# A change to a kernel

A Trainium2 kernel in Tile. Each change is traced through the code before it is run; then its result is given, and at the end why.

## The inputs

From the reference program:

~~~python
D_MODEL = 1024
BATCH = 1
SEQ = 2048
DEPTH = 1
D_CONV = 1024
CONV_WIDTH = 31
RWKV_HEAD = 64
RWKV_HEADS = D_MODEL // RWKV_HEAD
D_RWKV = RWKV_HEADS * RWKV_HEAD
DECAY_LORA = 64
AAA_LORA = 64
TS_WIDTH = 3 * D_RWKV + DECAY_LORA + AAA_LORA
SPLITS = (D_CONV, 2 * D_CONV, 3 * D_CONV, 3 * D_CONV + TS_WIDTH, 3 * D_CONV + TS_WIDTH + D_RWKV, 3 * D_CONV + TS_WIDTH + D_RWKV + D_MODEL)
D_IN = 3 * D_CONV + TS_WIDTH + D_RWKV + 2 * D_MODEL
RWKV_SPLITS = (D_RWKV, 2 * D_RWKV, 3 * D_RWKV, 3 * D_RWKV + DECAY_LORA)
RMS_EPS = 1e-6
LN_EPS = 1e-5
GN_EPS = 64e-5
L2_EPS = 1e-12
kernel_name = 'hybrid_conformer_conv_rwkv7_adaln'
_drawn_inputs = setup_inputs
def setup_inputs(seed: int = 0) -> dict:
    key = jax.random.key(seed)
    ks = jax.random.split(key, 24)
    f32 = jnp.float32
    nrm = lambda k, shape, s: jax.random.normal(k, shape, f32) * s
    L = DEPTH
    return {
        'x': nrm(ks[0], (BATCH, SEQ, D_MODEL), 1.0),
        'c': nrm(ks[1], (BATCH, D_MODEL), 1.0),
        'ada_w': nrm(ks[2], (L, D_MODEL, 3 * D_MODEL), 0.5 * D_MODEL ** -0.5),
        'ada_b': nrm(ks[3], (L, 3 * D_MODEL), 0.01),
        'norm_g': 1.0 + nrm(ks[4], (L, D_MODEL), 0.1),
        'w_in': nrm(ks[5], (L, D_MODEL, D_IN), D_MODEL ** -0.5),
        'conv_k': nrm(ks[6], (L, CONV_WIDTH, D_CONV), CONV_WIDTH ** -0.5),
        'conv_b': nrm(ks[7], (L, D_CONV), 0.01),
        'conv_ln_g': 1.0 + nrm(ks[8], (L, D_CONV), 0.1),
        'conv_ln_b': nrm(ks[9], (L, D_CONV), 0.01),
        'w_conv_out': nrm(ks[10], (L, D_CONV, D_MODEL), D_CONV ** -0.5),
        'rwkv_mu': jax.random.uniform(ks[11], (L, TS_WIDTH), f32, 0.0, 1.0),
        'rwkv_w0': jax.random.uniform(ks[12], (L, D_RWKV), f32, -6.0, -1.0),
        'rwkv_w2': nrm(ks[13], (L, DECAY_LORA, D_RWKV), 0.1 * DECAY_LORA ** -0.5),
        'rwkv_a0': nrm(ks[14], (L, D_RWKV), 0.1),
        'rwkv_a2': nrm(ks[15], (L, AAA_LORA, D_RWKV), 0.5 * AAA_LORA ** -0.5),
        'rwkv_k_k': 0.85 + nrm(ks[16], (L, D_RWKV), 0.05),
        'rwkv_k_a': 1.0 + nrm(ks[17], (L, D_RWKV), 0.05),
        'rwkv_r_k': nrm(ks[18], (L, RWKV_HEADS, RWKV_HEAD), 0.1),
        'rwkv_gn_g': 1.0 + nrm(ks[19], (L, D_RWKV), 0.1),
        'rwkv_gn_b': nrm(ks[20], (L, D_RWKV), 0.01),
        'w_rwkv_out': nrm(ks[21], (L, D_RWKV, D_MODEL), D_RWKV ** -0.5),
        'w_out': nrm(ks[22], (L, D_MODEL, D_MODEL), D_MODEL ** -0.5),
        'final_g': 1.0 + nrm(ks[23], (D_MODEL,), 0.1),
    }
def setup_inputs(seed=0):
    import zlib
    import numpy as np
    out = dict(_drawn_inputs(seed))
    spreads = {}
    factors = {'ada_b': 8.0,
     'conv_b': 8.0,
     'conv_ln_g': 7.354,
     'conv_ln_b': 64.0,
     'rwkv_w2': 8.0,
     'rwkv_a0': 8.0,
     'rwkv_k_k': 5.188,
     'rwkv_k_a': 5.671,
     'rwkv_gn_g': 5.049,
     'rwkv_gn_b': 64.0}
    for name, (base, spread) in spreads.items():
        noise = np.random.default_rng([zlib.crc32(name.encode()), seed]).standard_normal(out[name].shape)
        drawn = base * np.exp(spread * noise) if base else spread * noise
        out[name] = __import__('jax').numpy.asarray(drawn.astype(out[name].dtype))
    for name, factor in factors.items():
        out[name] = (out[name] * factor).astype(out[name].dtype)
    return out
~~~

## The kernel

This version passes the check below. Parts that the changes do not touch are left out, as marked.

~~~python
import math
from contextlib import ExitStack, nullcontext
import concourse.bass as bass
import concourse.tile as tile
from concourse import mybir
from concourse.masks import make_identity
from concourse._compat import with_exitstack
F32 = mybir.dt.float32
F32R = mybir.dt.float32r
I32 = mybir.dt.int32
AF = mybir.ActivationFunctionType
ALU = mybir.AluOpType
AX = mybir.AxisListType
PSUM = bass.MemoryType.PSUM
DRAM = bass.MemoryType.DRAM
P = 128
D = 1024
KT = D // P
TB = 512
NTT = TB // P
CH = 64
NCH = TB // CH
# ... lines 23 to 25 left out
RMS_EPS, LN_EPS, GN_EPS, L2_EPS = 1e-6, 1e-5, 64e-5, 1e-12
# ... lines 27 to 37 left out
TRE = 1
MS = 1
WB = 6
LDB = 8
SLACK = 2.0
LEND = 1
LATE_W = ((), (1, 1, 2, 2), (1, 1, 2, 2), (0, 0, 0, 0))
NWX, NRAW, NRAWX, NLD, LDQ, POOLW, PRE = 4, 4, 2, 4, 4.0, 0.0, ()
KEPT = ("in",)
# ... lines 47 to 53 stand in the diff
AHEAD = 0.7
BANKS = {"aux": 2, "late": 1, "xo": 2}
# ... lines 56 to 63 stand in the diff
        ("rwkv_mu", 25), ("rwkv_w0", 8), ("rwkv_a0", 8), ("rwkv_k_k", 8), ("rwkv_k_a", 8),
        ("rwkv_gn_g", 8), ("rwkv_gn_b", 8), ("rwkv_r_k", 8)]
VOFF, _o = {}, 0
for _n, _w in VECS:
    VOFF[_n] = (_o, _w)
    _o += _w
NV = _o
@with_exitstack
def hybrid_block(ctx: ExitStack, tc: tile.TileContext, x, vecs, convk, w2a2, final_g, ada, w_in, w_co, w_ro, w_o, crow, out,
                 seq=2048, groups=(0, 1, 2, 3), phase2=True, dbg=None):
    NB = seq // TB
# ... lines 75 to 91 left out
    lanes = [0.0] * LANES
    SLOW = {"dA": 0.2, "dT": 0.79, "La": 1.03, "dn": 0.19, "As": 0.18}
    FREE = {"DVE": 0.085, "ACT": 0.1, "POOL": 0.045}
    rows = {}
    def note(name, op, out, ins, extra=0.0, wide=()):
# ... lines 97 to 123 left out
        elif name == "SP":
            t = max(t, lanes[0])
            vt["SP"] = t + 0.45 + (0.2 if k_[:2] in ("dT", "La", "dn") else 0.0)
            vt["DMA"] = max(vt["DMA"], t) + SLOW.get(k_[:2], size(out) * out.shape[0] * 4 / DMA_RATE)
            end = vt["DMA"] + (LOAD if on_chip(out) else STORE)
            lanes.append(end)
            del lanes[0]
        else:
# ... lines 132 to 136 left out
            elif name == "DVE":
# ... lines 138 to 141 left out
                elif op == "reciprocal":
# ... lines 143 to 163 left out
    class Lane:
        def __init__(self, eng, name):
            self.eng, self.name = eng, name
        def __getattr__(self, op):
            f = getattr(self.eng, op)
            def call(*a, **k):
# ... lines 170 to 176 left out
                note(self.name, op, out_, ins_, 0.12 if acc_ is not None else 0.0, wide_)
                if acc_ is not None:
# ... lines 179 to 192 left out
    def poll():
        go = True
        while go:
            go = False
            for t in tasks:
                w = t.when()
                if w is not None and w <= now[0]:
# ... lines 200 to 206 left out
    def until(pred):
        poll()
        while not pred():
            ws = [w for w in (t.when() for t in tasks) if w is not None and w > now[0]]
# ... lines 211 to 216 left out
        at = now[0] + us
        return lambda: at
    def ok(*aps):
        ks = [key(a) for a in aps]
        return lambda: max(ready[q] for q in ks)
# ... lines 222 to 226 left out
    def when(f):
        return lambda: 0.0 if f() else None
    def bank(tag, n=1):
        def f():
            for t_, past in tags.items():
                if t_.startswith(tag + "_"):
# ... lines 233 to 242 left out
    def burst(*ws):
        w = both(*ws)
        def f():
            r = w()
            if r is None:
# ... lines 248 to 250 left out
    def joining(*ws):
        w = both(*ws)
        def f():
            r = w()
            return r if r is None else r + lag[0] + (JOIN if chains[0] and not kind[0] else 0.0)
# ... lines 256 to 267 left out
    class Slots(Ring):
# ... lines 269 to 272 left out
        def take(self, name):
            self.free.remove(min(self.free))
            slot = self.slots.pop(0)
# ... lines 276 to 278 left out
        def give(self, *ts):
            Ring.give(self, *ts)
            self.slots.extend(self.held.pop(key(t)) for t in ts)
# ... lines 282 to 285 left out
    dp = ctx.enter_context(tc.tile_pool(name="dp", bufs=1, space=DRAM))
    xT_dram = [dp.tile([P, KT, TB], F32, name=f"xT{b}", tag=f"xT{b}") for b in range(NB)]
    def scratch(n):
        return [[dp.tile([P, TB], F32, name=f"{n}{b}_{j}", tag=f"{n}{b}_{j}") for j in range(KT)] for b in range(NB)]
# ... lines 290 to 292 left out
    rl_d = dp.tile([P, TB], F32, name="rl_d", tag="rl_d")
    grow_d = dp.tile([D], F32, name="grow_d", tag="grow_d")
# ... lines 295 to 297 left out
    def vc(name, j=None):
        o, w = VOFF[name]
        return v[:, o:o + w] if j is None else v[:, o + j:o + j + 1]
# ... lines 301 to 305 left out
    def rsteps(y, x_, t, eng=None):
# ... lines 307 to 309 left out
        for _ in range(3):
# ... lines 311 to 316 left out
    def rsqrt(y, x_, pool, eng, t=None):
        if t is None:
            t = pool.tile(list(x_.shape), F32, name="rs_t", tag="rs_t")
        for _ in rsteps(y, x_, t, eng):
            pass
    def root(y, x_, t):
        nc.vector.tensor_scalar(out=y.bitcast(I32), in0=x_.bitcast(I32), scalar1=-0.5, scalar2=float(0x5F3759DF),
                                op0=ALU.mult, op1=ALU.add)
        for _ in range(3):
# ... lines 326 to 328 left out
    def flat(ap):
        return ap.rearrange("p a b -> p (a b)")
# ... lines 331 to 334 left out
    def slices(t_):
        cells_[t_.tensor.name] = math.prod(t_.shape[1:])
        t_ = flat(t_) if len(t_.shape) == 3 else t_
# ... lines 338 to 341 left out
    class Cells(Ring):
# ... lines 343 to 349 left out
        give = add
        def room(self, n=1):
            return lambda: sorted(c_[0] for c_ in self.cells)[n - 1] if len(self.cells) >= n else None
        def take(self):
            n = min(range(len(self.cells)), key=lambda i: self.cells[i][0])
            return self.cells.pop(n)[1]
    raws = Cells()
    raws.all = []
# ... lines 358 to 363 left out
    def combos(mat, u):
# ... lines 365 to 367 left out
        def kept_(i, n):
            return dp.tile([P, TB], F32R if n == "wl" else F32, name=f"{n}_{mat}{i}_{u}", tag=f"{n}_{mat}{i}_{u}")
        def part(i, t, store=True):
# ... lines 371 to 374 left out
            if mat in PRE:
                yield used_up(lo)
                nc.scalar.copy(lo.bitcast(F32R), t)
# ... lines 378 to 382 left out
        def scaled(t, i=None):
# ... lines 384 to 387 left out
            if i is not None:
                yield from part(i, t, mat == "o")
        def row(half):
            nc.sync.dma_start(gr, grow_d[half * TB:half * TB + TB].unsqueeze(0).broadcast_to([P, TB]))
        gr = lo = None
        held = [n_ for n_, c_ in (("w_a", True), ("w_b", True), ("w_c", True), ("w_lo", mat in PRE), ("w_gr", mat == "o")) if c_]
        yield hx.room(len(held), 1)
        held = {n_: hx.take(n_) for n_ in held}
        t0, t1, t2 = [held[n_] for n_ in ("w_a", "w_b", "w_c")]
        lo, gr = held.get("w_lo"), held.get("w_gr")
        if gr is not None:
# ... lines 399 to 406 left out
        if gr is not None:
# ... lines 408 to 424 left out
    def mm3k(ps, w, a, k, only=None):
# ... lines 426 to 428 left out
        for t, (ww, aa) in enumerate(((whi, ahi), (whi, alo), (wlo, ahi))):
            for q in range(ms if only in (None, t) else 0):
                qs = slice(q * NS, q * NS + NS)
                nc.tensor.matmul(ps[:, qs], ww[:, k, :], aa[k][:, qs], start=(k == 0 and t == 0 and q == 0),
                                 stop=(k == KT - 1 and t == 2 and q == ms - 1), skip_group_check=ms > 1)
# ... lines 434 to 444 left out
    class Load:
# ... lines 446 to 450 left out
        def steps(self):
            if len(self.src) == 3:
# ... lines 453 to 460 left out
                slot_ = wr.held.pop(key(t_))
# ... lines 462 to 465 left out
                if back is not None:
                    nc.sync.dma_start(lo.bitcast(F32), back.bitcast(F32))
                yield ok(raw)
                nc.scalar.copy(hi, raw)
                if back is None:
# ... lines 471 to 475 left out
                if back is None and self.src in plan:
                    i_ = "_".join(str(k) for k in self.src)
                    wlow[self.src] = dp.tile([P, TB], F32R, name=f"wl_{i_}", tag=f"wl_{i_}")
# ... lines 479 to 484 left out
            if back is not None:
# ... lines 486 to 491 left out
            if self.prior is not None:
                yield when(lambda: self.prior.hl is not None)
# ... lines 494 to 498 left out
            nc.scalar.copy(hi, st)
# ... lines 500 to 504 left out
            if name in KEPT:
                i = "_".join(str(k) for k in (n if isinstance(n, tuple) else (n,)))
                back = [dp.tile([P, KT, P], F32R, name=f"k{p_}_{name}{i}", tag=f"k{p_}_{name}{i}") for p_ in "hl"]
# ... lines 508 to 517 left out
    def ahead():
        while plan and len(loads) < (depth[0] if len(plan[0]) == 3 else 3):
            loads.append(Load(plan.pop(0)))
    def project(a, src):
        ahead()
        w = loads.pop(0)
# ... lines 524 to 547 left out
    l3 = ctx.enter_context(tc.tile_pool(name="l3", bufs=3))
    c1 = late.enter_context(tc.tile_pool(name="c1", bufs=1))
    lt = late.enter_context(tc.tile_pool(name="lt", bufs=2))
# ... lines 551 to 553 left out
    e1 = ctx.enter_context(tc.tile_pool(name="e1", bufs=1, side="right"))
    xp = ctx.enter_context(tc.tile_pool(name="xp", bufs=HXB, side="right"))
    hp = ctx.enter_context(tc.tile_pool(name="hp", bufs=1, side="right"))
    e2 = ctx.enter_context(tc.tile_pool(name="e2", bufs=2, side="right"))
    pa = ctx.enter_context(tc.tile_pool(name="pa", bufs=PAB, space=PSUM))
    ab = vc("ada_b")
    bones = c1.tile([P, P], F32R, name="bones")
    bf = lt.tile([P, P], F32, name="bf", tag="oc", bufs=OCB)
# ... lines 562 to 564 left out
    nc.vector.tensor_copy(bones, bf)
# ... lines 566 to 574 left out
    m64 = lt.tile([64, 2, CH], F32, name="m64", tag="oc", bufs=OCB)
# ... lines 576 to 579 left out
    for q_, i in ((0, 0), (1, 1), (2, 1), (3, 0)):
        nc.vector.tensor_copy(maskA[0:64, q_, :], m64[:, i, :])
# ... lines 582 to 595 left out
    t2r = Ring(T2B, lambda name: e2.tile([P, TB], F32, name=name, tag="t2", bufs=T2B))
    wr = Slots([lambda name: whl.tile([P, KT, P], F32R, name=name, tag="w", bufs=WB)] * WB)
    def xnorm(b, tts):
        held = []
        for tt in tts:
            t0 = b * TB + tt * P
# ... lines 602 to 604 left out
            for half in range(2):
                xt = hx.take("xt")
                nc.sync.dma_start(xt, x[t0:t0 + P, half * TB:half * TB + TB])
                xh.append(xt)
            xq = hx.take("xsq")
            for half in range(2):
                yield ok(xh[half])
                nc.scalar.activation(xq, xh[half], AF.Square, accum_out=ss[:, half:half + 1])
# ... lines 613 to 622 left out
            held.append((tt, xh))
        for tt, xh in held:
            for kh in range(2):
# ... lines 626 to 637 left out
                nc.sync.dma_start(xT_dram[b][:, kh * 4:kh * 4 + 4, tt * P:(tt + 1) * P], xo)
                hx.give(xf)
    def hsplit(h, k, src):
        hi = hp.tile([P, TB], F32R, name="h_hi", tag="h_hi", bufs=HB)
        lo = hp.tile([P, TB], F32R, name="h_lo", tag="h_lo", bufs=HB)
        with tc.high_priority(HP):
            nc.scalar.copy(hi, src)
# ... lines 645 to 647 left out
    def hload(src, hfs, b=0):
        yield when(lambda: normed[0] >= b)
        for k in range(KT):
# ... lines 651 to 653 left out
            else:
                yield when(lambda: pairs_[-1].done)
                hf = e1.tile([P, TB], F32, name="hf", tag="sq")
# ... lines 657 to 664 left out
    def hprep0():
        srow = l3.tile([P, D], F32, name="srow", tag="KR", bufs=KRB)
        stmp = l3.tile([P, D], F32, name="stmp", tag="KR", bufs=KRB)
        nc.sync.dma_start(srow, crow.unsqueeze(0).broadcast_to([P, D]))
# ... lines 669 to 674 left out
        mod = lt.tile([P, 24], F32, name="mod", tag="rn")
# ... lines 676 to 696 left out
        def wsplit():
# ... lines 698 to 700 left out
            else:
                hi = l3.tile([P, KT, P], F32R, name="w_f", tag="tk", bufs=TKB)
                lo = (l3.tile([P, KT, P], F32R, name="w_f", tag="tk", bufs=TKB) if i == 2 else
                      lt.tile([P, KT, P], F32R, name="w_f", tag="La", bufs=1))
            nc.scalar.copy(hi, wst[i])
# ... lines 706 to 708 left out
        def wkeep(i):
            back = kept[("in", tiles_[i])] = [dp.tile([P, KT, P], F32R, name=f"k{p_}_in{tiles_[i]}",
# ... lines 711 to 713 left out
        ss = e2.tile([P, 5, NTT], F32, name="ss0", tag="ss0", bufs=1)
        s2, ss, rs, rt = ss[:, 0:2, :], ss[:, 2, :], ss[:, 3, :], ss[:, 4, :]
        sq_ = [hx0("xsq0") for _ in range(2)]
        for tt in range(NTT // 2):
            for half in range(2):
                hs = slice(half * TB, half * TB + TB)
                nc.scalar.activation(sq_[0], xs[tt][:, hs], AF.Square, accum_out=s2[:, half, tt:tt + 1])
                xd = xs[tt + 2][:, hs]
                nc.vector.scalar_tensor_tensor(out=sq_[1], in0=xd, scalar=1.0, in1=xd, op0=ALU.mult, op1=ALU.mult,
                                               accum_out=s2[:, half, tt + 2:tt + 3])
# ... lines 724 to 727 left out
        dg = e2.tile([P, NTT, P], F32, name="dg", tag="yj", bufs=1)
        for tt in range(NTT):
            nc.scalar.mul(dg[:, tt, :], ident, rs[:, tt:tt + 1])
# ... lines 731 to 733 left out
        def turned(k):
            pt = (pl, pc)[k % 2].tile([P, NTT, P], F32, name="ps_x", tag=("late", "acc")[k % 2])
            for tt in range(NTT):
                nc.tensor.matmul(pt[:, tt, :], xs[tt][:, k * P:(k + 1) * P], dg[:, tt, :], start=(tt == 0),
                                 stop=(tt == NTT - 1), skip_group_check=True)
# ... lines 739 to 754 left out
        for k in range(KT):
# ... lines 756 to 760 left out
            if k + 4 == KT:
                for _ in range(2):
                    loads.append(Load(plan.pop(0), False))
                    next_.append(loads[-1].steps())
                    for _ in range(2):
# ... lines 766 to 773 left out
            nc.scalar.activation(hf, flat(hp_[k]), AF.Identity, scale=g_col[:, ks], bias=shift_col[:, ks])
# ... lines 775 to 804 left out
        return t_.rearrange("p c (f t) -> p c f t", t=CH)[:, :, 0::3, :]
    def inner(t_):
        return t_[:, :, CH:3 * CH]
    def prow(e):
        return slice(64, 128) if e == 0 else slice(0, 64)
    def vrow(e):
        return slice(0, 64) if e == 0 else slice(64, 128)
    kcol, rcol = prow, vrow
    locked = [False]
    def free():
# ... lines 815 to 824 stand in the diff
        yield ok(wl)
# ... lines 826 to 831 stand in the diff
        pw = pa.tile([P, TB], F32, name="aux", tag="aux")
        nc.tensor.matmul(pw, wl[:, 0, :], lora[0], start=True, stop=False)
        nc.tensor.matmul(pw, wlo[:, 0, :], lora[0], start=False, stop=True)
        M = e1.tile([P, TB], F32, name="M", tag="M")
        nc.scalar.activation(M, pw, AF.Tanh, scale=0.5, bias=w0h[:, pr:pr + 1])
        pq = pa.tile([P, TB], F32, name="aux", tag="aux")
        nc.tensor.matmul(pq, wl[:, 1, :], lora[1], start=True, stop=False)
        nc.tensor.matmul(pq, wlo[:, 1, :], lora[1], start=False, stop=True)
        ta = e1.tile([P, TB], F32, name="ta", tag="ta", bufs=1)
        nc.scalar.activation(ta, pq, AF.Tanh, scale=0.5, bias=a0h[:, pr:pr + 1])
        E1 = e1.tile([P, NCH, CH + 1], F32, name="E1", tag="E1", bufs=1)
# ... lines 843 to 849 left out
        E2 = e1.tile([P, TB], F32, name="E2", tag="E2")
# ... lines 851 to 854 left out
        yield when(lambda: G.prior is None or G.prior.chained)
        pe = l3.tile([P, NCH], F32, name="pe", tag="pe", bufs=4)
        nc.gpsimd.tensor_copy(pe, E1[:, :, CH])
        Asb = l3.tile([P, 2, NCH, P], F32, name="As", tag="As", bufs=ASB)
        G.As.append(Asb)
        KR = l3.tile([P, NCH // 2, 4 * CH], F32, name="KR", tag="KR", bufs=KRB)
        BK = l3.tile([P, NCH // 2, 4 * CH], F32, name="BK", tag="BK", bufs=BKB)
        k4 = k.rearrange("p (c e t) -> p c e t", e=2, t=CH)
        E1x = E1[:, :, 0:CH].rearrange("p (c e) t -> p c e t", e=2)
        E1i = E1[:, :, 1:].rearrange("p (c e) t -> p c e t", e=2)
        E24 = E2.rearrange("p (c e t) -> p c e t", e=2, t=CH)
        sq = e1.tile([P, TB], F32, name="sq", tag="sq")
        nc.scalar.activation(sq, k, AF.Square, scale=vc("rwkv_k_k", pr))
        for e in range(2):
            nc.vector.scalar_tensor_tensor(out=KR[:, :, CH * (1 + e):CH * (2 + e)], in0=k4[:, :, e, :],
# ... lines 870 to 881 stand in the diff
        nc.vector.scalar_tensor_tensor(out=inner(BK), in0=y.rearrange("p (c n) -> p c n", n=2 * CH),
                                       scalar=hkk[:, pr:pr + 1], in1=E2.rearrange("p (c n) -> p c n", n=2 * CH),
                                       op0=ALU.mult, op1=ALU.mult)
        yield ok(y)
        nc.scalar.activation(ta, ta, AF.Identity, scale=hka[:, pr:pr + 1], bias=ka1[:, pr:pr + 1])
        yield ok(ta)
        nc.gpsimd.tensor_tensor(out=ta, in0=ta, in1=k, op=ALU.mult)
        ta4 = ta.rearrange("p (c e t) -> p c e t", e=2, t=CH)
        nc.gpsimd.tensor_tensor(out=outer(BK), in0=ta4, in1=E24, op=ALU.mult)
# ... lines 891 to 895 left out
        rk = e1.tile([P, TB], F32, name="rk", tag=RKT)
        nc.vector.scalar_tensor_tensor(out=rk, in0=r, scalar=hrk[:, pr:pr + 1], in1=ta, op0=ALU.mult, op1=ALU.mult)
        rh = e1.tile([P, TB], F32R, name="rh", tag=RHT)
        yield ok(rk)
        nc.scalar.copy(rh, rk)
        yield ok(rh)
        rlo = e1.tile([P, TB], F32R, name="s_lo", tag="E2")
        nc.gpsimd.tensor_tensor(out=rlo, in0=rk, in1=rh.bitcast(F32), op=ALU.subtract)
        for c4 in range(NCH // 4):
            yield joining(ok(BK, KR), free, bank("aux", 2))
            pA = [pa.tile([P, 2, 256], F32, name="aux", tag="aux") for _ in range(2)]
            for c in range(4):
                cc, e = (c4 * 4 + c) // 2, c % 2
                es = slice(e * 128, e * 128 + 128)
                for hh in range(2):
                    hs = slice(64 * hh, 64 * hh + 64)
                    nc.tensor.matmul(pA[hh][:, c // 2, es], BK[hs, cc, es], KR[hs, cc, es],
                                     start=(c == 0), stop=(c == 3), skip_group_check=True)
            for hh in range(2):
                nc.vector.tensor_tensor(
                    out=Asb[:, hh, c4 * 4:c4 * 4 + 4, :].rearrange("p (a e) n -> p a (e n)", e=2),
                    in0=pA[hh], in1=flat(maskA).unsqueeze(1).broadcast_to([P, 2, 256]), op=ALU.mult)
        G.tri += 1
        tk = l3.tile([P, NCH, P], F32, name="tk", tag="tk", bufs=TKB)
        for c4 in range(NCH // 4):
# ... lines 921 to 925 left out
            nc.scalar.copy(tk[:, c4 * 4:c4 * 4 + 4, :], pt)
        yield burst(ok(rlo), free, bank("aux"))
        pb = pa.tile([P, TB], F32, name="aux", tag="aux")
        nc.tensor.matmul(pb, bones, rh, start=True, stop=False)
        nc.tensor.matmul(pb, bones, rlo, start=False, stop=True)
        nc.scalar.copy(rk, pb)
        yield when(lambda: "v" in box and (G.prior is None or G.prior.normed))
        if q_ == 0:
            G.uv = l3.tile([P, NCH, 2, P], F32, name="uv", tag="uv", bufs=2)
        uv = G.uv
# ... lines 936 to 938 left out
        for tt in range(NTT):
            nc.tensor.transpose(pv[:, tt, :], vv[:, tt * P:(tt + 1) * P], ident)
        for e in range(2):
            nc.scalar.copy(uv[vrow(e), e::2, q_, :], pv[vrow(e)])
        G.R[q_].update(KR=KR, tk=tk, pe=pe)
        G.pairs += 1
        yield ok(uv, rk)
        nc.gpsimd.tensor_tensor(out=vv, in0=rk, in1=vv, op=ALU.mult)
        yield ok(vv)
        nc.sync.dma_start(bv_dram[b][pr], vv)
# ... lines 949 to 957 stand in the diff
        return t_.rearrange("p h c t -> p (h c) t")
    def group(G, before):
        g, b, As, R = G.g, G.b, G.As, G.R
        yield when(lambda: G.tri == 2)
        yield ok(*As)
        dA = dp.tile([2, 2, NCH // 2, 2, 2, 32, 32], F32, name="dA", tag="dA", bufs=2)
        dT = dp.tile([32, 2, 2, NCH // 2, 2, 2, 32], F32, name="dT", tag="dT", bufs=2)
        for q in range(2):
            for e in range(2):
                p0 = 64 - 64 * e
                for bk in range(2):
                    sl = slice(p0 + 32 * bk, p0 + 32 * bk + 32)
                    nc.sync.dma_start(dA[q, :, :, e, bk].rearrange("h c s t -> s (h c) t"), heads(As[q])[sl, e::2, sl])
        if (b, g) == (NB - 1, 3):
            La = l3.tile([P, 32, 32], F32, name="La", tag="BK", bufs=BKB)
        else:
            yield when(lambda: before is None or before.merged)
            La = lt.tile([P, 32, 32], F32, name="La", tag="La", bufs=1)
# ... lines 976 to 990 stand in the diff
            nc.gpsimd.tensor_copy(TTf[sl, half::34], dn[sl, half::2])
        yield ok(La)
        nc.vector.tensor_tensor(out=La, in0=La, in1=dn.unsqueeze(1).broadcast_to([P, 32, 32]), op=ALU.mult)
        tmp = lt.tile([P, 16, 32], F32, name="itmp", tag="i2")
        yield ok(La, TT)
        for j in range(31):
            yield idle("POOL", 0.5)
            ni, nt = j // 2 + 1, 31 - j
            nc.gpsimd.tensor_tensor(out=tmp[:, :ni, :nt], in0=La[:, j:j + 1, j + 1:].broadcast_to([P, ni, nt]),
                                    in1=TT[:, :ni, j:j + 1].broadcast_to([P, ni, nt]), op=ALU.mult)
            nc.gpsimd.tensor_tensor(out=TT[:, :ni, j + 1:], in0=TT[:, :ni, j + 1:], in1=tmp[:, :ni, :nt],
                                    op=ALU.add)
        dTl = dT.rearrange("(i w) q h c e k t -> w (q h c e k) i t", w=2)
# ... lines 1004 to 1009 stand in the diff
                p0 = 64 - 64 * e
                for bk in range(2):
                    sl = slice(p0 + 32 * bk, p0 + 32 * bk + 32)
                    nc.sync.dma_start(heads(As[q])[sl, e::2, sl], dT[:, q, :, :, e, bk, :].rearrange("i h c t -> i (h c) t"))
                yield idle("SP", 0.1)
        yield when(lambda: G.pairs == 2 and (before is None or before.chained))
        uv = G.uv
        yield ok(*As)
        Tn = lt.tile([P, 2, 2, NCH // 2, CH], F32, name="Tn", tag="La", bufs=1)
        Qs = lt.tile([P, 2, 2, NCH // 2, 32], F32, name="Qs", tag="i2")
# ... lines 1020 to 1024 left out
        every = [(q, hh, c) for q in range(2) for hh in range(2) for c in range(NCH // 2)]
        nc.gpsimd.memset(Tn[:, :, :, :, right], 0.0)
        for b_, col in ((0, left), (1, right)):
# ... lines 1028 to 1031 left out
            if b_ == 0:
# ... lines 1033 to 1035 left out
                pq = [p_.tile([P, 2, 2, NCH // 2, 32], F32, name=n_, tag=n_) for p_, n_ in ((pl, "late"), (pa, "aux"))]
                for n in range(32):
                    e, (q, hh, c) = n % 2, every[n // 2]
                    lo_, hi_ = quarters(e)
                    nc.tensor.matmul(pq[e][hi_, q, hh, c, :], As[q][lo_, hh, 2 * c + e, hi_], Tn[lo_, q, hh, c, left],
                                     start=(n < 2), stop=(n >= 30), skip_group_check=True)
# ... lines 1042 to 1046 left out
        for n, (q, hh, c) in enumerate(every):
            for e in range(2):
                hi_ = quarters(e)[1]
                nc.tensor.matmul(pq[e][hi_, q, hh, c, :], As[q][hi_, hh, 2 * c + e, hi_], Qs[hi_, q, hh, c, :],
                                 start=(n == 0), stop=(n == 15), skip_group_check=True)
# ... lines 1052 to 1056 left out
        def banks():
            return [p_.tile([P, NCH // 2, P], F32, name=n_, tag=n_) for p_, n_ in ((pl, "late"), (pa, "aux"))]
        py = banks()
        xv = [px.tile([P, 2, 2, P], F32, name="xo", tag="xo") for _ in range(2)]
        for n in range(32):
            e, cc, hh, m = n % 2, n // 2 % 4, n // 8 % 2, n // 2 % 8
            q, pr_, vr, hs = (n // 16) ^ e, prow(e), vrow(e), slice(64 * hh, 64 * hh + 64)
            kw = dict(start=(m == 0), stop=(m == 7), skip_group_check=True)
            nc.tensor.matmul(py[q][pr_, cc, hs], Tn[pr_, q, hh, cc, :], tk[q][pr_, 2 * cc + e, hs], **kw)
# ... lines 1066 to 1068 left out
        with tc.high_priority(HP):
            for e in range(2):
                for half in range(2):
                    nc.scalar.copy(uv[prow(e), 4 * half + e:4 * half + 4:2], xv[half][prow(e)])
# ... lines 1073 to 1077 left out
        for n in range(16):
            e, cc, hh = n % 2, n // 2 % 4, n // 8
            for q in range(2):
                pr_ = prow(e ^ q)
                nc.tensor.matmul(pg[e ^ q].rearrange("p c (h n) -> p h c n", h=2)[prow(e), hh, cc, :], Tn[pr_, q, hh, cc, :],
                                 As[q][pr_, hh, 2 * cc + (e ^ q), rcol(e ^ q)], start=(n < 2), stop=(n >= 14),
                                 skip_group_check=True)
        with tc.high_priority(HP):
            for e in range(2):
                for q, cp in enumerate((nc.scalar.copy, nc.vector.tensor_copy)):
                    cp(As[q][prow(e), :, e::2, rcol(e)], pg[e].rearrange("p c (h n) -> p h c n", h=2)[prow(e ^ q)])
        locked[0], G.merged = False, True
# ... lines 1090 to 1092 left out
        xo = [px.tile([P, 4, P], F32, name="xo", tag="xo") for _ in range(2)]
        every = [(q, hh, slice(64 * hh, 64 * hh + 64)) for hh in range(2) for q in range(2)]
        for c in range(NCH):
# ... lines 1096 to 1098 left out
            Se = lt.tile([P, 2, P], F32, name="Se", tag="Se", bufs=1)
            for q in range(2):
                nc.tensor.matmul(b_[:, q, :], R[q]["KR"][:, cc, es], Sg[:, q, :], start=(q == 0), stop=False,
                                 skip_group_check=True)
# ... lines 1103 to 1107 left out
            if e == 0:
                for q in range(2):
                    nc.tensor.matmul(b_[:, 2 + q, :], R[q]["tk"][:, c, :], uv[:, c, q, :], start=False, stop=(q == 1),
                                     skip_group_check=True)
            else:
                for q, hh, hs in every:
                    nc.tensor.matmul(b_[hs, 2 + q, 0:64], R[q]["tk"][:, c, hs], uv[:, c, q, hs], start=False,
                                     stop=(q + hh == 2), skip_group_check=True)
            if e:
                for n, (q, hh, hs) in enumerate(every):
                    for i in range(2):
                        nc.tensor.matmul(xo[i][vrow(i), q, hs], As[q][:, hh, c - 1 + i, rcol(i)], uv[:, c - 1 + i, q, hs],
                                         start=False, stop=(n == 3), skip_group_check=True)
            with tc.high_priority(HP):
                for q, hh, hs in every:
# ... lines 1123 to 1125 left out
            if e:
                with tc.high_priority(HP):
                    for i in range(2):
                        nc.scalar.copy(O[vrow(i), cc], xo[i][vrow(i), 0:2])
            yield step(Sg, uv)
        G.chained = True
# ... lines 1132 to 1134 left out
        st = lt.tile([P, 16], F32, name="gst", tag="gst")
        rs = lt.tile([P, 16], F32, name="grs", tag="grs")
        def r4(a):
            return a.rearrange("p (a b) -> p a b", a=NTT)
        def bc(a):
            return r4(a).unsqueeze(3).broadcast_to([P, NTT, 4, 64])
# ... lines 1141 to 1144 left out
        for half in range(2):
            yield ok(uv)
            Dm = lt.tile([P, 8, 64], F32, name="Dm", tag="oc", bufs=OCB)
            nc.scalar.activation(Dm.rearrange("p (a b) n -> p a b n", a=2), O16[:, half * 2:half * 2 + 2], AF.Square)
            yield ok(Dm)
            nc.vector.tensor_reduce(out=st[:, half * 8:half * 8 + 8], in_=Dm, axis=AX.X, op=ALU.add)
        nc.vector.tensor_scalar(out=st, in0=st, scalar1=1.0 / 64, scalar2=GN_EPS, op0=ALU.mult, op1=ALU.add)
        yield idle("DVE", AHEAD + 0.1)
        rsqrt(rs, st, lt, nc.vector)
# ... lines 1154 to 1156 left out
        yield when(lambda: G.gated)
        for q in range(2):
            pr = 2 * g + q
            yield hx.room(2)
            zb, zr = hx.take("zb"), hx.take("zr")
            nc.sync.dma_start(zb, bv_dram[b][pr])
            nc.sync.dma_start(zr, ro_dram[b][pr])
            yield burst(free, bank("late"))
            po = pl.tile([P, NTT, P], F32, name="late", tag="late")
            for tt in range(NTT):
                nc.tensor.transpose(po[:, tt, :], O[:, tt, q, :], ident)
            oc = lt.tile([P, TB], F32, name="oc", tag="oc", bufs=OCB)
            nc.scalar.activation(oc, flat(po), AF.Identity, scale=hgg[:, pr:pr + 1], bias=hgb[:, pr:pr + 1])
            G.normed = q == 1
# ... lines 1171 to 1175 left out
            nc.sync.dma_start(z_dram[b][pr], oc)
# ... lines 1177 to 1192 left out
    def conv(b, h, j):
# ... lines 1194 to 1199 left out
        def value(ps, before):
            if before:
                yield when(lambda: before[0].done)
# ... lines 1203 to 1213 left out
    def taps(b, j, u, before):
        if before is not None:
            yield when(lambda: before.done)
# ... lines 1217 to 1225 left out
        if b + 1 == NB and j == 0:
            yield hx.room(1)
            ysum.append(hx.take("ysum"))
            nc.scalar.copy(ysum[0], yj)
        elif b + 1 == NB:
# ... lines 1231 to 1237 left out
    def lnorm_first(b, hx, ys=None):
        def yload(j):
            yj = hx.take("lny")
            nc.sync.dma_start(yj, y_dram[b][j])
            if b + 1 == NB:
                ready[key(yj)] += SLACK
            return yj
        eng = nc.vector if b + 1 == NB else nc.gpsimd
        if ys is None:
# ... lines 1247 to 1260 left out
        nc.scalar.copy(mean, ps)
# ... lines 1262 to 1287 left out
        for n, _ in enumerate(rsteps(rl, qs, rt)):
# ... lines 1289 to 1292 left out
        if b + 1 == NB:
# ... lines 1294 to 1321 left out
    def lora_parts(lf, out_):
# ... lines 1323 to 1325 left out
        lw = e1.tile([P, TB], F32R, name="lw", tag="lw")
        la = e1.tile([P, TB], F32R, name="la", tag="la")
# ... lines 1328 to 1330 left out
        for dst, sl, os_ in todo_:
            nc.scalar.copy(dst[sl], lf[sl])
# ... lines 1333 to 1339 left out
        for dst, sl, os_ in todo_:
            nc.scalar.copy(dst[os_], lx[os_])
        hx.give(lf, ll, lx)
        out_.extend((lw, la))
    def gate_col():
        sr = []
        yield hx.room(5, 1)
        pre = [(hx.take("sr"), hx.take("srt")) for _ in range(2)]
        for half in range(2):
            hs = slice(half * TB, half * TB + TB)
            s_, t_ = pre[half]
            nc.sync.dma_start(s_, crow[hs].unsqueeze(0).broadcast_to([P, TB]))
# ... lines 1352 to 1359 left out
        for k in range(KT):
            yield hx.room(2, 1)
            sts = []
            for half in range(2):
                st_ = hx.take("ada")
                nc.sync.dma_start(st_, ada[16 + k][:, half * TB:half * TB + TB])
                sts.append(st_)
            for half in range(2):
                yield both(ok(sts[half]), idle("DVE", AHEAD + 0.1))
                nc.vector.scalar_tensor_tensor(out=sts[half], in0=sts[half], scalar=1.0, in1=sr[half], op0=ALU.mult,
                                               op1=ALU.mult, accum_out=hg[:, half, k:k + 1])
                hx.give(sts[half])
# ... lines 1372 to 1379 left out
        nc.scalar.copy(gt[0:KT, 0:P], pt[0:KT, 0:P])
# ... lines 1381 to 1383 left out
    def sides(b, g):
        if b + 1 < NB:
# ... lines 1386 to 1390 left out
        if b and g == (0 if b + 1 == NB else 1):
            yield from lnorm_first(b - 1, hx)
            if b + 1 == NB:
                yield from lend(LEND)
        if b:
            for _ in range(LATE_W[b][g]):
                yield from combos(*later.pop(0))
# ... lines 1398 to 1401 left out
    def side_work():
        for n in range(4 * NB):
            yield when(lambda: reached[0] >= n)
            yield from sides(n // 4, n % 4)
    def lend(n):
        yield hx.room(n)
        for _ in range(n):
# ... lines 1409 to 1411 left out
    def last_norm():
        yield when(lambda: len(convs) == KT * NB and convs[-1].done)
        yield from lnorm_first(NB - 1, more, ysum[0])
    def proj(h, ti, name, box):
        def steps(ps, before):
            dst = yield from shifted(ps, ti, lambda: e1.tile([P, TB], F32, name=name, tag=name))
            box[name[0]] = dst
        def waits(ps, before):
            if before:
                yield when(lambda: before[0].done)
            yield from steps(ps, before)
        evac(waits(front.pop(ti) if ti in front else project(h, ("in", ti)), pairs_[-2:-1]))
    def order(b, g):
        cj, gj = [2 * g, 2 * g + 1], {w: [2 * g, 2 * g + 1] for w in "1234"}
        todo = [(w, (cj if w == "c" else gj[w]).pop(0)) for w in FILL]
        if b + 1 == NB:
            todo = [(w_[0], int(w_[1])) for w_ in LAST[g].split()]
        def fill(n):
            for _ in range(n):
                yield todo.pop(0)
        if b and g == 0:
            yield from fill(1)
        for q in range(2):
            for name, t_ in (("k", T_K), ("r", T_R), ("vv", T_V)):
                yield name, q, t_ + 2 * g + q
            yield from fill(len(todo) if q else FIRST_LAST if (b, g) == (NB - 1, 3) else FIRST)
    T_OF = {"1": T_ROG, "2": T_COG, "3": T_GR, "4": T_GC}
    for b in range(NB):
# ... lines 1440 to 1450 left out
    plan.extend([(m, i, u) for s_ in range(NB // 2) for m in ("ro", "co", "o") for i in
                 ((0, 4, 6, 2, 1, 3, 5) if s_ or m != "ro" else (0, 1, 6, 4, 2, 3, 5)) for u in range(4)])
    def slot(b, g, h, lora, new):
        G = opened(b, g, h, lora)
        reached[0] += 1
        if reached[0] == 4 * NB - 1:
            lag[0] = 0.0
        groups_.append(Task(group(G, Gs[-1] if Gs else None), 0))
        Gs.append(G)
        items, box, hfs = list(order(b, g)), {}, []
        for n, it in enumerate(items):
            rest = len(items) - n
            if new is not None and rest == (4 if b + 1 < NB else HLAST):
                if b + 1 < NB:
# ... lines 1465 to 1467 left out
            if new is not None and rest == 1:
                khook[0] = lambda k: hstep(new, hfs, k)
            if len(it) == 3:
                if it[0] == "k":
                    box = {}
                    pairs_.append(Task(pair_after(G, it[1], box, pairs_[-1] if pairs_ else None), 2))
# ... lines 1474 to 1477 left out
            else:
                gates(b, h, it[1], it[0])
                if it == ("1", 2 * g + 1):
                    G.gated = True
            khook[0] = None
    Gs, pairs_, groups_, side = [], [], [], []
    def pair_after(G, q, box, before):
        if before is not None:
            yield when(lambda: before.done)
        yield from pair(G, q, box)
    with tc.manual_schedule():
# ... lines 1489 to 1508 left out
        for b in range(NB):
            lora = []
            evac(lora_split(front.pop(T_LORA) if T_LORA in front else project(h, ("in", T_LORA)), lora))
# ... lines 1512 to 1514 left out
            if new is not None:
# ... lines 1516 to 1526 left out
        class Held:
            def __init__(self, make, room=None):
                self.make, self.rooms, self.got = make, room, {}
            def room(self, n):
                return when(lambda: True) if n in self.got or self.rooms is None else self.rooms()
# ... lines 1532 to 1547 left out
        def parts(src, q):
            yield both(ok(src), ch.room())
            hl_ = ch.take()
            nc.scalar.copy(hl_[0], src)
# ... lines 1552 to 1560 left out
        class Combos:
# ... lines 1562 to 1568 left out
            def subs(self, prev):
# ... lines 1570 to 1576 left out
                for k in range(4):
# ... lines 1578 to 1581 left out
                    x11, x22, t2 = b11[k][1](), b22[k][1](), self.spare.pop(0)
# ... lines 1583 to 1624 left out
        def wino(mat, quads, order, bank_, sink):
            turn[0] += 1
            for i in order:
                q, ws = quads[i], []
                for n in range(4):
                    if n == 0 or mat != "o":
                        for _ in range(4 if mat == "o" else 1):
# ... lines 1632 to 1638 left out
                    for k in range(4):
                        until(lambda: len(q) > k)
                        w_ = ws[k if mat == "o" else n]
                        for t, (a_, b_) in enumerate(((0, 0), (0, 1), (1, 0))):
                            kw = dict(start=(start and k == 0 and t == 0), stop=(stop and k == 3 and t == 2),
                                      skip_group_check=True)
# ... lines 1645 to 1779 left out
        def lend_cells():
# ... lines 1781 to 1795 left out
            sp = more_["sp"] = ctx.enter_context(tc.tile_pool(name="sp", bufs=1, reuse_waits="tile"))
# ... lines 1797 to 1860 left out
        def final(b0):
# ... lines 1862 to 1868 left out
            sq = sp.tile([P, 2, 4, 2], F32, name="sq8", tag="sq8", bufs=2)
# ... lines 1870 to 1955 left out
~~~

## The check

Each version is built for the chip and then run in the instruction-level simulator with its race detector on. The run must end, and the outputs must be finite and agree with the reference within bounds. A version can fail by a data race, a semaphore race, a deadlock, NaN or inf, wrong values, a read of memory that it has not written, or a refusal by the build. The simulator fills memory that was never written with NaN and refuses most reads of bytes that still belong to an earlier tile. Tile gives a tile its slot at its first write; tiles of one tag take their slots in the order in which the code first writes them, while other ready work may be reordered; a deadlock over slots is found when the kernel is built.

## Change 1, to the kernel above

~~~diff
--- before.py
+++ after.py
@@ -47,7 +47,7 @@
 FILL = ("c", "1", "3", "4", "2", "c", "1", "3", "4", "2")
 LAST = ("c0 10 20 c1 21 11 22 c2 23", "c3 12 24 c4 25 13 26 c5 27", "c6 14 30 c7 31 15 32 33 34 35",
         "16 36 37 40 41 17 42 43 44 45 46 47")
-DMA_RATE = 405e3
+DMA_RATE = 365e3
 FIRST = 5
 FIRST_LAST = 1
 HLAST = 9
@@ -56,8 +56,8 @@
 JOIN, LAG = 6.0, 1.0
 SEM = 0.13
 CHL = 0.3
-STORE, LANES = 1.5, 8
-LOAD = 2.4
+STORE, LANES = 2.2, 8
+LOAD = 2.8
 XN = ((0, 1), (2, 3), (), ())
 T_VAL, T_GATE, T_COG, T_R, T_K, T_V, T_LORA, T_ROG, T_GC, T_GR = 0, 8, 16, 24, 32, 40, 48, 49, 57, 65
 VECS = [("c", 8), ("ada_b", 24), ("norm_g", 8), ("conv_b", 8), ("conv_ln_g", 8), ("conv_ln_b", 8),
@@ -815,10 +815,16 @@
         return None if locked[0] else 0.0
     class Group:
         pass
+    lowrank = []
+    def low_rank(pr):
+        wf = e1.tile([P, 2, P], F32, name="wf", tag="wf")
+        nc.sync.dma_start(wf, w2a2[pr])
+        lowrank.append(wf)
     def pair(G, q_, box):
         b, pr = G.b, 2 * G.g + q_
-        wf = e1.tile([P, 2, P], F32, name="wf", tag="wf")
-        nc.sync.dma_start(wf, w2a2[pr])
+        if not lowrank:
+            low_rank(pr)
+        wf = lowrank.pop()
         wl = e1.tile([P, 2, P], F32R, name="wl", tag="wl", bufs=WLL)
         yield ok(wf)
         nc.scalar.copy(wl, wf)
@@ -826,6 +832,8 @@
         for i in range(2):
             sl = slice(64 * i, 64 * i + 64)
             nc.gpsimd.tensor_tensor(out=wlo[sl, i, :], in0=wf[sl, i, :], in1=wl[sl, i, :].bitcast(F32), op=ALU.subtract)
+        if (b, pr) != (NB - 1, KT - 1):
+            low_rank((pr + 1) % KT)
         yield when(lambda: len(G.lora) == 2)
         lora = G.lora
         yield burst(ok(wl, wlo, *lora), free, bank("aux", 2))
@@ -870,12 +878,12 @@
                                            scalar=vc("rwkv_k_k", pr), in1=E1x[:, :, e, :], op0=ALU.mult, op1=ALU.mult)
         yield burst(ok(sq), free, bank("aux"))
         pss = pa.tile([P, TB], F32, name="aux", tag="aux")
-        nc.tensor.matmul(pss, bones.bitcast(F32), sq, start=True, stop=True)
-        ssr = e1.tile([P, TB], F32, name="ssr", tag="sq")
-        nc.scalar.copy(ssr, pss)
-        yield ok(ssr)
-        for hh in range(2):
-            nc.sync.dma_start(G.dN[q_, hh:hh + 1].rearrange("o c e k t -> o (c e k t)"), ssr[64 * hh:64 * hh + 1])
+        for tt in range(NTT):
+            nc.tensor.matmul(pss[:, tt:2 * NTT:NTT], sq[:, tt * P:tt * P + P], bones.bitcast(F32)[:, 0::64],
+                             start=(tt == 0), stop=(tt == NTT - 1), skip_group_check=True)
+        if q_ == 0:
+            G.sd = lt.tile([P, 2, 2 * NTT], F32, name="sd", tag="rn")
+        nc.scalar.copy(G.sd[:, q_], pss[:, 0:2 * NTT])
         yield ok(E2)
         y = e1.tile([P, TB], F32, name="y", tag=YT)
         nc.vector.scalar_tensor_tensor(out=y, in0=ta, scalar=1.0, in1=k, op0=ALU.add, op1=ALU.mult)
@@ -949,9 +957,8 @@
     def opened(b, g, h, lora):
         G = Group()
         G.b, G.g, G.h, G.lora, G.tri, G.pairs, G.chained, G.gated, G.normed = b, g, h, lora, 0, 0, False, False, False
-        G.merged = False
+        G.merged = G.inverted = False
         G.prior, G.uv, G.As = Gs[-2] if len(Gs) > 1 else None, None, []
-        G.dN = dp.tile([2, 2, NCH // 2, 2, 2, 32], F32, name="dN", tag="dN", bufs=3)
         G.R = [{}, {}]
         return G
     def heads(t_):
@@ -976,15 +983,21 @@
         dAl = dA.rearrange("q h c e k s t -> (q h c e k) s t")
         for half in range(2):
             nc.sync.dma_start(La[64 * half:64 * half + 64], dAl)
+        yield when(lambda: before is None or before.inverted)
         TT = lt.tile([P, 16, 32], F32, name="TT", tag="TT", bufs=1)
         TTf = TT.rearrange("p a b -> p (a b)")
         nc.gpsimd.memset(TT, 0.0)
+        sd, sT = [lt.tile([P, 32], F32, name="dn", tag="dn") for _ in range(2)]
+        yield ok(G.sd)
+        nc.vector.tensor_scalar(out=sd.rearrange("p (a b) -> p a b", a=2), in0=flat(G.sd).unsqueeze(1).broadcast_to([P, 2, 16]),
+                                scalar1=L2_EPS * L2_EPS, scalar2=-1.0, op0=ALU.max, op1=ALU.mult)
+        nc.vector.reciprocal(sd, sd)
+        nc.vector.transpose(sT, sd)
         dn = lt.tile([P, 32], F32, name="dn", tag="dn")
+        yield ok(sT)
         for half in range(2):
-            nc.sync.dma_start(dn[64 * half:64 * half + 64], G.dN.rearrange("q h c e k t -> (q h c e k) t"))
-        yield ok(dn)
-        nc.vector.tensor_scalar(out=dn, in0=dn, scalar1=L2_EPS * L2_EPS, scalar2=-1.0, op0=ALU.max, op1=ALU.mult)
-        nc.vector.reciprocal(dn, dn)
+            for i in range(4):
+                nc.sync.dma_start(dn[64 * half + i:64 * half + 64:4], sT[32 * i + 16 * half:32 * i + 16 * half + 16])
         yield ok(dn, TT)
         for half in range(2):
             sl = slice(64 * half, 64 * half + 64)
@@ -1004,6 +1017,7 @@
         yield ok(TT)
         for half in range(2):
             nc.sync.dma_start(dTl[half], TT[64 * half:64 * half + 64])
+        G.inverted = True
         yield ok(dT)
         for q in range(2):
             for e in range(2):
~~~

### Trace

1. The diff, hunk by hunk.
- `DMA_RATE`, `STORE`, `LOAD`: constants of the emission-time model in `note`; no operand.
- `low_rank`: the `wf` load (pool `e1`, tag `wf`, one slot) moves into a helper with the list `lowrank`.
- A prefetch `low_rank((pr + 1) % KT)` follows the `wlo` subtracts.
- The sum of squares: one matmul becomes four into `pss[:, tt:8:4]` (tag `aux`); `ssr` and the `dN` stores go; `G.sd` [128, 2, 8] arrives in pool `lt`, tag `rn`.
- `opened`: the flag `inverted` is added, the DRAM tile `dN` removed.
- `group`: a wait on `before.inverted`; `sd`, `sT`, `dn` all on tag `dn` of `lt`; a VectorE transpose; eight SBUF-to-SBUF DMAs into `dn`.
- `G.inverted = True` after the `dTl` stores.

2. Timing constants. They shift when generators resume, and so the emission order. Dependencies are drawn per tile access, so values do not change with them while conflicting accesses keep their order of emission.

3. Prefetch. Does each pair pop its own weights? `pair_after` holds `yield when(lambda: before.done)`, so pairs are serial. Trip (b=0, pr=0): list empty, loads `w2a2[0]`, pops, prefetches 1. Trip (0,7): prefetches `8 % 8 = 0`, which (1,0) pops. Trip (3,7): no prefetch. With one slot, the new `wf` is first written after the old one's printed readers, `nc.scalar.copy(wl, wf)` and the two GpSimd subtracts, all emitted earlier. The slot frees without a cycle. Lines 826 to 831 stand in the diff and show no later read of `wf`.

4. New matmuls. `sq[:, tt*128:tt*128+128]` is stationary (K=128 channels, M=128 tokens); the moving operand `bones.bitcast(F32)[:, 0::64]` is columns 0 and 64, N=2. The slice `tt:8:4` gives columns tt and tt+4: (0,4), (1,5), (2,6), (3,7). Does `start` only at tt=0 leave stale sums? The Trainium skill, PSUM — Partial Sum Buffer, states that the first flag clears the bits of the whole bank over the written quadrants, that a strided output sets bits only on addressed columns, and that a later matmul overwrites where the bit is clear. All 128 partitions are written and the columns are disjoint, so each lands as an overwrite. Column h*4+tt holds head h, token tt*128+p. Both operands are fp32, and the fp32 output starts element-aligned in one bank.

5. The evacuation. `nc.scalar.copy(G.sd[:, q_], pss[:, 0:2 * NTT])` reads columns 0 to 7, all written. ScalarE may read PSUM. Is `G.sd` complete before `group` reads it? `group` begins with `yield when(lambda: G.tri == 2)`, and `G.tri += 1` comes after the copy in each pair, so both halves are written. Flat column = q*8 + h*4 + tt.

6. Tag `rn`, two slots. `mod` in `hprep0` (96 bytes per partition) also uses it; `G.sd` needs 64 bytes, so no growth. Does a long-lived `mod` block the ring? Its readers lie in later lines, which are left out. If `mod` is released early, `G.sd` of group n+2 takes the slot of group n. That write sits in pair(n+2, 0) after `yield when(lambda: G.prior is None or G.prior.chained)`, with prior = group n, and `chained` is set long after group n's `tensor_scalar` read of `G.sd`. The reuse is then ordered behind an emitted read. A `mod` that lives on would leave one slot and a tighter ring; no printed line reads `mod` after its creation.

7. Layout of `dn`. The old content was row r = (q h c e k), column t, with token = c*128 + e*64 + k*32 + t, copied into both halves. So r = (q*8 + h*4 + c)*4 + (2e + k), with c = tt. New: `sd[p, a*16 + j] = f(G.sd[p, j])`, a in 0..1. The Trainium skill, VectorE: DVE Perf Modes, states that this transpose works on 32×32 blocks independently, so `sT[32i + j', t] = sd[32i + t, j']`. Token in tile p = 32i + t gives i = 2e + k. The DMA sends `sT[32i + 16*half + j]` to `dn[64*half + i + 4j]`. Check half=0, i=0: partitions 0,4,…,60 from 0..15. Half=0, i=3: 3,…,63 from 96..111. Half=1, i=2: 66,…,126 from 80..95, where j' = 16 + j is the duplicate. Row i + 4j equals r. All 128 partitions are covered once, 16 rows each side.

8. Legality of the stepped partition range. The destination steps four partitions in dim 0. The Trainium skill, DMA: Bandwidth & Descriptors, warns of later dims that step whole partitions and says the partition comes from dim 0; here only dim 0 steps and the later dim is 32 contiguous fp32. For a dim-0 step above one on a DMA the Trainium skill does not say. The rows are disjoint, so no byte is written twice. A refusal remains a small open risk.

9. Arithmetic. `max(x, 1e-24) * -1` then `reciprocal` is elementwise and now precedes the permutation. The floor gives -1e24 at worst, finite in fp32. The in-place `nc.vector.reciprocal(sd, sd)` overlaps exactly, and its neighbours on VectorE are chained by read-after-write on `sd`. Every instruction has one SBUF input starting at partition 0.

10. Tag `dn`: three tiles, two slots of 128 bytes. Order of first writes: `sd` slot A, `sT` slot B, `dn` needs `sd` released; its last reader is the transpose, emitted before the DMAs and not dependent on `dn`. So `dn` takes A while `sT` stays in B. Next group: `sd'` needs a free slot, `sT'` another; `sT` is released after its eight DMAs, `dn` after the `TTf` copies and `La * dn`. Are those emitted first? `yield when(lambda: before is None or before.inverted)` closes this, since the flag is set after them and after the last reader of the one-slot `TT`. It also covers (3,3), which skips the `merged` wait.

11. Removed blocks. Dropping `ssr` removes one user of tag `sq` and `yield ok(ssr)`, a timing yield only. `sq` is released after the four matmuls, and `hf` on that tag waits for `pairs_[-1].done`. Both printed users of `G.dN` are removed. In `note`, the key "dn" prices each of the eight DMAs at 0.19 with destination on chip, which touches only emission time.

12. Weighing. No printed line produces a certain fault. The riskiest new access is the stepped-partition write into `dn`, whose mapping matches the old layout in step 7 and whose slot reuse is closed by the `before.inverted` wait. Smaller risks, in order met: a build refusal of that pattern or the strided matmul, then a slot deadlock on `rn` under the new emission order. The forecast is a pass.

Verdict before the run: it passes the check (chance of passing: 77 in 100).

### Result

The version passed the check.

## Why change 1 passed

A near version deadlocked:

~~~text
DeadlockException: Deadlock detected!
Tile TT_23544 (needed by I-23545, InstMemset from kernel.py::170) is waiting for a slot of tag 'TT' (without tag= or offset=, a tile's tag is its name) of pool 'lt' (bufs=1); all of that tag's slots are held by TT_22827.
Tile th_23701 (needed by I-23702, InstActivation from kernel.py::170) is waiting for a slot of tag 't2' of pool 'e2' (bufs=2); all of that tag's slots are held by th_23566, th_23623.
If the tiles on a line above must be live at the same time, raise bufs= for their tag or give some of them another tag.
  line 1964, in kernel: with tile.TileContext(nc, schedule_with_timeline_sim=True) as tc:
~~~

From that version to this one:

~~~diff
--- before.py
+++ after.py
@@ -958,5 +958,5 @@
         G = Group()
         G.b, G.g, G.h, G.lora, G.tri, G.pairs, G.chained, G.gated, G.normed = b, g, h, lora, 0, 0, False, False, False
-        G.merged = False
+        G.merged = G.inverted = False
         G.prior, G.uv, G.As = Gs[-2] if len(Gs) > 1 else None, None, []
         G.R = [{}, {}]
@@ -984,4 +984,5 @@
         for half in range(2):
             nc.sync.dma_start(La[64 * half:64 * half + 64], dAl)
+        yield when(lambda: before is None or before.inverted)
         TT = lt.tile([P, 16, 32], F32, name="TT", tag="TT", bufs=1)
         TTf = TT.rearrange("p a b -> p (a b)")
@@ -1017,4 +1018,5 @@
         for half in range(2):
             nc.sync.dma_start(dTl[half], TT[64 * half:64 * half + 64])
+        G.inverted = True
         yield ok(dT)
         for q in range(2):
~~~

The change could most easily have broken on slot reuse across consecutive groups. `TT` has `bufs=1`, and tag `dn` of pool `lt` now carries three tiles per group on two slots. The rule comes from the message: a tile waits for a slot of its tag while an earlier tile holds it.

In the near version `TT_23544`, needed by the memset `I-23545` (`nc.gpsimd.memset(TT, 0.0)`), waits for the only slot, held by `TT_22827`. Most groups are held back by `before.merged`, which is set after the readers of `TT`. The branch `(b, g) == (NB - 1, 3)` has no such wait, so that group is likely the one named. Its memset is emitted under `tc.manual_schedule()` while the previous group's 31-step loop on the same GpSimd queue, or its `dTl` stores, are likely still unemitted. The `th` tiles on `t2` are likely blocked behind this; the lines that take and read them are not printed.

`yield when(lambda: before is None or before.inverted)`, with `G.inverted = True` after the `dTl` stores, puts every printed access to the old `TT` ahead of the new memset. The original kernel had the same `TT` lines without this wait. For group `(NB - 1, 3)` no printed line protected them there; likely only the old emission timing did (not run in isolation). The chip behaviour of the stepped `dn` DMA is not run.

The trace in hindsight. Step 10 decided it: it named the `before.inverted` wait, the one-slot `TT` and group (3,3). The near version's message confirms `TT` and its single slot; it does not name the group.

Step 9's "Every instruction has one SBUF input starting at partition 0" holds for the three VectorE instructions that the step treats, but is worded too widely: the eight `dn` DMAs read `sT` from partitions 0, 16, 32, 48, 64, 80, 96 and 112. Step 2 treated new emission order as harmless to values and did not link it to `TT`.

Step 6 rested on left-out lines for `mod`; step 8 left a refusal open. The result settles both for this build: no deadlock on `rn`, no refusal of the stepped DMA or the strided matmul.

To carry over. When a change moves emission order in a kernel of interleaved tasks, check for each one-slot tag that a wait places the new tile's first write after the previous tile's last reader. Check special-case branches that skip the usual wait, such as the last group.
